# A change to a kernel

A Trainium2 kernel in Tile for eight cores. Each change is traced through the code before it is run; then its result is given, and at the end why.

## The inputs

From the reference program:

~~~python
D_MODEL = 1024
BATCH = 1
SEQ = 512
DEPTH = 1
DIFF_HEADS = 4
DIFF_QK_DIM = 64
DIFF_V_DIM = 2 * DIFF_QK_DIM
DIFF_WIDTH = DIFF_HEADS * DIFF_V_DIM
MOBA_HEADS = 8
MOBA_HEAD_DIM = 64
MOBA_WIDTH = MOBA_HEADS * MOBA_HEAD_DIM
MOBA_BLOCK = 256
MOBA_TOPK = 3
MOBA_Q_CHUNK = 16
MIX_WIDTH = DIFF_WIDTH + MOBA_WIDTH
IN_WIDTH = 4 * DIFF_WIDTH + 4 * MOBA_WIDTH
N_BUCKETS = 32
MAX_DISTANCE = 128
N_BIAS_HEADS = DIFF_HEADS + MOBA_HEADS
Q_BLOCK = 128
NORM_EPS = 1e-6
SUBLN_EPS = 1e-5
NEG = -1e30
kernel_name = "hymba_diff_moba_hybrid"
_drawn_inputs = setup_float32
def setup_float32(seed: int = 0) -> dict:
    key = jax.random.key(0)
    ks = jax.random.split(key, 8)
    x = jax.random.normal(ks[0], (BATCH, SEQ, D_MODEL), jnp.float32)
    norm_pre_g = 1.0 + 0.02 * jax.random.normal(ks[1], (DEPTH, D_MODEL), jnp.float32)
    w_in = jax.random.normal(ks[2], (DEPTH, D_MODEL, IN_WIDTH), jnp.float32) * D_MODEL ** -0.5
    diff_lambda = 0.1 * jax.random.normal(ks[3], (DEPTH, 4, DIFF_QK_DIM), jnp.float32)
    diff_subln_g = 1.0 + 0.02 * jax.random.normal(ks[4], (DEPTH, DIFF_V_DIM), jnp.float32)
    w_out = jax.random.normal(ks[5], (DEPTH, MIX_WIDTH, D_MODEL), jnp.float32) * MIX_WIDTH ** -0.5
    norm_post_g = 1.0 + 0.02 * jax.random.normal(ks[6], (DEPTH, D_MODEL), jnp.float32)
    rel_bias = 0.2 * jax.random.normal(ks[7], (N_BUCKETS, N_BIAS_HEADS), jnp.float32)
    return {"x": x, "norm_pre_g": norm_pre_g, "w_in": w_in, "diff_lambda": diff_lambda,
            "diff_subln_g": diff_subln_g, "w_out": w_out, "norm_post_g": norm_post_g,
            "rel_bias": rel_bias}
def setup_float32(seed=0):
    import zlib
    import numpy as np
    out = dict(_drawn_inputs(seed))
    spreads = {}
    factors = {'diff_lambda': 8.0, 'diff_subln_g': 4.119, 'norm_post_g': 3.88}
    for name, (base, spread) in spreads.items():
        noise = np.random.default_rng([zlib.crc32(name.encode()), seed]).standard_normal(out[name].shape)
        drawn = base * np.exp(spread * noise) if base else spread * noise
        out[name] = __import__('jax').numpy.asarray(drawn.astype(out[name].dtype))
    for name, factor in factors.items():
        out[name] = (out[name] * factor).astype(out[name].dtype)
    return out
def setup_inputs():
    return {k: jnp.asarray(v).astype(jnp.bfloat16) for k, v in setup_float32(0).items()}
~~~

## The kernel

This version passes the check below.

~~~python
import math
import numpy as np
from concourse import bass, mybir
F32 = mybir.dt.float32
BF16 = mybir.dt.bfloat16
ALU = mybir.AluOpType
ACT = mybir.ActivationFunctionType
GROUPS = [list(range(8))]
NEG = -1.0e30
N_BUCKETS, MAX_DISTANCE = 32, 128
def input_shard_spec():
    return {"w_in": (None, None, "core_a")}
def _bucket(n):
    n = np.maximum(n, 0)
    exact = N_BUCKETS // 2
    nf = np.maximum(n, 1).astype(np.float32)
    large = exact + (
        np.log(nf / np.float32(exact), dtype=np.float32)
        / np.float32(math.log(MAX_DISTANCE / exact))
        * np.float32(N_BUCKETS - exact)
    ).astype(np.int32)
    return np.where(n < exact, n, np.minimum(large, N_BUCKETS - 1))
def _bias_table():
    dist = np.arange(255, -128, -1)
    t = np.zeros((33, 383), np.float32)
    ok = dist >= 0
    t[_bucket(dist)[ok], np.nonzero(ok)[0]] += 1.0
    t[31, ok] -= 1.0
    t[32, ~ok] = 1.0
    return t
def _role_table():
    t = np.zeros((8, 27), np.float32)
    for r in range(8):
        diff = r < 4
        t[r, :3] = [-0.5, 1.0, 0.0] if diff else [0.0, 0.0, 1.0]
        for c in range(2):
            t[r, 3 + 12 * c + (r if diff else 2 * r - 4 + c)] = 1.0
    return t
def kernel(tc, ins, outs):
    with (
        tc.sbuf_pool(name="const", bufs=1) as cp,
        tc.sbuf_pool(name="work", bufs=2) as wp,
        tc.psum_pool(name="psA", bufs=5) as psA,
        tc.psum_pool(name="psP", bufs=2) as psP,
        tc.psum_pool(name="psO", bufs=1) as psO,
        tc.manual_schedule(),
    ):
        hT = [cp.tile([128, 2, 4, 8, 32], BF16, name=f"hT{c}") for c in range(2)]
        oT = [cp.tile([128, 8, 32], BF16, name=f"oT{c}") for c in range(2)]
        gat = [cp.tile([128, 8, 256], BF16, name=f"gat{c}") for c in range(2)]
        with tc.collective(
            replica_groups=GROUPS, shared_outs=[t[:] for t in hT + oT + gat], sems=8
        ) as cc:
            _body(tc, ins, outs[0], cp, wp, psA, psP, psO, cc, hT, oT, gat)
def _body(tc, ins, out, cp, wp, psA, psP, psO, cc, hT, oT, gat):
    nc = tc.nc
    x, w_in, w_out = ins["x"], ins["w_in"], ins["w_out"]
    bias_tab = nc.inline_tensor(_bias_table(), name="bias_tab")
    role_tab = nc.inline_tensor(_role_table(), name="role_tab")
    LAM0 = 0.8 - 0.6 * math.exp(0.0)
    AX = mybir.AxisListType.X
    def const(value, name, dtype=F32, shape=(128, 1)):
        t = cp.tile(list(shape), dtype, name=name)
        nc.vector.memset(t[:], value)
        return t
    xt = cp.tile([128, 2, 256], BF16, name="xt")
    w = cp.tile([128, 8, 4, 128], BF16, name="w")
    wo = cp.tile([128, 8, 1024], BF16, name="wo")
    w_view = w_in[0].rearrange("(n p h) (i c) -> p n (h i) c", n=4, h=2, i=4)
    def load_w(eng, col, n):
        eng.dma_start(
            out=w[:, 2 * n : 2 * n + 2].rearrange("p h i c -> p (h i) c"),
            in_=w_view[:, n, :, bass.ds(col, 128)],
        )
    nc.scalar.preload_act_table_set("natural_log_exp_and_others")
    pid_s = nc.sync.partition_id()
    pid_a = nc.scalar.partition_id()
    x_view = x[0].rearrange("(c r) (n f) -> n r c f", c=2, n=4)
    row0 = nc.sync.snap(pid_s * 32)
    nc.sync.dma_start(out=xt[:, 0, :], in_=x_view[:, bass.ds(row0, 32), 0, :])
    row_a = nc.scalar.snap(pid_a * 32)
    nc.scalar.dma_start(out=xt[:, 1, :], in_=x_view[:, bass.ds(row_a, 32), 1, :])
    col_a = nc.scalar.snap((pid_a % 4) * 128)
    load_w(nc.scalar, col_a, 0)
    g_pre = cp.tile([128, 8], BF16, name="g_pre")
    nc.sync.dma_start(
        out=g_pre[:].rearrange("p (n h) -> p n h", h=2),
        in_=ins["norm_pre_g"][0].rearrange("(n p h) -> p n h", n=4, h=2),
        allow_slow_non_contiguous=True,
    )
    col_s = nc.sync.snap((pid_s % 4) * 128)
    load_w(nc.sync, col_s, 1)
    role = cp.tile([128, 27], F32, name="role")
    nc.sync.dma_start(out=role[:], in_=role_tab[bass.ds(pid_s, 1), :].broadcast_to([128, 27]))
    relb = cp.tile([32, 12], BF16, name="relb")
    nc.sync.dma_start(out=relb[:], in_=ins["rel_bias"][:, :])
    btab = cp.tile([33, 383], F32, name="btab")
    nc.sync.dma_start(out=btab[:], in_=bias_tab[:])
    load_w(nc.sync, col_s, 2)
    ones = const(1.0, "ones", BF16, (128, 128))
    one = const(1.0, "one")
    ident = cp.tile([128, 128], BF16, name="ident")
    nc.gpsimd.affine_select(
        out=ident[:], in_=ones[:], pattern=[[-1, 128]], compare_op=ALU.is_equal,
        fill=0.0, base=0, channel_multiplier=1,
    )
    junkw = const(0.0, "junkw", BF16, (128, 512))
    eps6 = const(1e-6, "eps6")
    eps5 = const(1e-5, "eps5")
    mean = const(1.0 / 128.0, "mean", BF16, (128, 128))
    relb16 = cp.tile([33, 2], BF16, name="relb16")
    nc.vector.memset(relb16[32:33, :], NEG)
    qz = [cp.tile([128, 2, 256], BF16, name=f"qz{c}") for c in range(2)]
    for c in range(2):
        nc.vector.memset(qz[c][64:128, 0, :], 0.0)
        nc.vector.memset(qz[c][0:64, 1, :], 0.0)
    id32 = cp.tile([128, 32], F32, name="id32")
    nc.vector.tensor_reduce(
        out=id32[:], in_=ident[:].rearrange("p (n a) -> p a n", n=4), axis=AX, op=ALU.add
    )
    comb = cp.tile([128, 4, 32], BF16, name="comb")
    nc.vector.tensor_scalar(
        out=comb[:], in0=id32[:].unsqueeze(1).broadcast_to([128, 4, 32]),
        scalar1=1.0 / 1024.0, scalar2=None, op0=ALU.mult,
    )
    comb2 = comb[:].rearrange("p n a -> p (n a)")
    def heat(k, n=512):
        for _ in range(k):
            hw = psO.tile([128, 512], F32, name="o")
            nc.tensor.matmul(hw[:, 0:n], lhsT=ones[:], rhs=junkw[:, 0:n], start=True, stop=True)
    def power(name, ss, eps, expo):
        t = wp.tile(list(ss.shape), F32, name=name + "_t")
        nc.scalar.activation(t[:], ss, ACT.Ln, bias=eps[:])
        r = wp.tile(list(ss.shape), F32, name=name + "_r")
        nc.scalar.activation(r[:], t[:], ACT.Exp, scale=expo)
        return r
    heat(5)
    ssx = wp.tile([128, 2], BF16, name="ssx")
    junk = wp.tile([128, 2, 256], F32, name="xj")
    with nc.allow_low_precision(reason="partial sums of squares feed a bf16 matmul"):
        nc.scalar.activation(junk[:, 0, :], xt[:, 0, :], ACT.Square, accum_out=ssx[:, 0:1])
        nc.vector.tensor_tensor_reduce(
            out=junk[:, 1, :], in0=xt[:, 1, :], in1=xt[:, 1, :], scale=1.0, scalar=0.0,
            op0=ALU.mult, op1=ALU.add, accum_out=ssx[:, 1:2],
        )
    sx = psA.tile([128, 2], F32, name="bank")
    nc.tensor.matmul(sx[:], lhsT=comb2, rhs=ssx[:], start=True, stop=True)
    heat(1, 256)
    rx = power("rx", sx[:], eps6, -0.5)
    hs = [cp.tile([128, 2, 4, 32], BF16, name=f"hs{c}") for c in range(2)]
    tps = []
    for c in range(2):
        dx = wp.tile([128, 128], BF16, name="dx")
        nc.vector.tensor_scalar(
            out=dx[:], in0=ident[:], scalar1=rx[:, c : c + 1], scalar2=None, op0=ALU.mult
        )
        tp = psP.tile([128, 2, 128], F32, name="pt")
        tps.append(tp)
        for hh in range(2):
            nc.tensor.matmul(
                tp[:, hh, :], lhsT=xt[:, c, hh::2], rhs=dx[:],
                start=(hh == 0), stop=True, skip_group_check=True,
            )
    def share(c):
        nc.vector.tensor_tensor(
            out=hs[c][:], in0=tps[c][:].rearrange("p h (n a) -> p h n a", n=4),
            in1=g_pre[:].rearrange("p (n h) -> p h n", h=2).unsqueeze(3).broadcast_to([128, 2, 4, 32]),
            op=ALU.mult,
        )
        dst = hT[c][:].rearrange("p h n r a -> p (h n) r a")
        inc = cc.remote_dma_broadcast_einops(
            dst, hs[c][:].rearrange("p h n a -> p (h n) a"),
            remote_sem=cc.sems[c], repeat="R p f a -> S p f R a",
        )
        cc.wait_inc(cc.sems[c], inc, acquire=[dst])
    share(0)
    nc.vector.tensor_copy(w[0:1, 6:8, 0, 0:1], hs[0][0:1, :, 0, 0:1])
    load_w(nc.sync, col_s, 3)
    pick = wp.tile([32, 2, 12], F32, name="pick")
    nc.vector.tensor_tensor(
        out=pick[:], in0=relb[:].unsqueeze(1).broadcast_to([32, 2, 12]),
        in1=role[0:32, 3:27].rearrange("p (c h) -> p c h", c=2), op=ALU.mult,
    )
    with nc.allow_low_precision(reason="one of the twelve terms is nonzero"):
        nc.vector.tensor_reduce(out=relb16[0:32, :], in_=pick[:], axis=AX, op=ALU.add)
    share(1)
    btab16 = cp.tile([33, 383], BF16, name="btab16")
    nc.scalar.copy(btab16[:], btab[:])
    heat(4)
    vp = psA.tile([2, 383], F32, name="bank")
    nc.tensor.matmul(vp[:], lhsT=relb16[:], rhs=btab16[:], start=True, stop=True)
    vec = cp.tile([2, 383], BF16, name="vec")
    nc.scalar.copy(vec[:], vp[:])
    bS = cp.tile([128, 2, 256], BF16, name="bS")
    for c in range(2):
        src = vec[c : c + 1, 127:128]
        nc.scalar.dma_start(
            out=bS[:, c, :], in_=bass.AP(src.tensor, src.offset, [src.ap[0], [-1, 128], [1, 256]])
        )
    heat(2, 256)
    lamp = cp.tile([128, 4, 64], BF16, name="lamp")
    nc.sync.dma_start(out=lamp[:], in_=ins["diff_lambda"][0:1].broadcast_to([128, 4, 64]))
    subg = cp.tile([128, 1], BF16, name="subg")
    nc.sync.dma_start(
        out=subg[:], in_=ins["diff_subln_g"][0:1, :].rearrange("o p -> p o"),
        allow_slow_non_contiguous=True,
    )
    gpost = cp.tile([128, 256], BF16, name="gpost")
    for n in range(4):
        nc.sync.dma_start(
            out=gpost[32 * n : 32 * n + 32, :],
            in_=ins["norm_post_g"][0:1, 256 * n : 256 * n + 256].broadcast_to([32, 256]),
        )
    expo, flag, nflag = (role[:, k : k + 1] for k in range(3))
    lprod = cp.tile([128, 2, 64], F32, name="lprod")
    nc.gpsimd.tensor_tensor(out=lprod[:], in0=lamp[:, 0::2, :], in1=lamp[:, 1::2, :], op=ALU.mult)
    lsum = cp.tile([128, 2], F32, name="lsum")
    nc.vector.tensor_reduce(out=lsum[:], in_=lprod[:], axis=AX, op=ALU.add)
    lexp = cp.tile([128, 2], F32, name="lexp")
    nc.scalar.activation(lexp[:], lsum[:], ACT.Exp)
    ml = cp.tile([128, 1], F32, name="ml")
    nc.gpsimd.tensor_tensor(out=ml[:], in0=lexp[:, 1:2], in1=lexp[:, 0:1], op=ALU.subtract)
    nc.gpsimd.tensor_scalar(
        out=ml[:], in0=ml[:], scalar1=-LAM0, scalar2=flag, op0=ALU.add, op1=ALU.mult
    )
    nc.gpsimd.tensor_tensor(out=ml[:], in0=ml[:], in1=nflag, op=ALU.add)
    gscale = cp.tile([128, 1], F32, name="gscale")
    nc.gpsimd.tensor_scalar(
        out=gscale[:], in0=subg[:], scalar1=1.0 - LAM0, scalar2=flag, op0=ALU.mult, op1=ALU.mult
    )
    nc.gpsimd.tensor_tensor(out=gscale[:], in0=gscale[:], in1=nflag, op=ALU.add)
    nc.vector.tensor_copy(wo[0:1, :, 0:1], hT[0][0:1, 0, 0, :, 0:1])
    for t in range(8):
        nc.sync.dma_start(out=wo[:, t], in_=w_out[0, 128 * t : 128 * t + 128, :])
    kT = [cp.tile([128, 256], BF16, name=f"kT{c}") for c in range(2)]
    v1 = [cp.tile([128, 2, 2, 128], BF16, name=f"v1{c}") for c in range(2)]
    gate = [cp.tile([128, 256], F32, name=f"gate{c}") for c in range(2)]
    ogT = [cp.tile([128, 256], BF16, name=f"ogT{c}") for c in range(2)]
    fin = [cp.tile([128, 256], BF16, name=f"fin{c}") for c in range(2)]
    st = {}
    def hrow(c, k):
        return hT[c][:, k % 2, k // 2].rearrange("p r a -> p (r a)")
    def proj_qk(c, ks=range(8)):
        if 0 in ks:
            st["qk", c] = psA.tile([128, 2, 256], F32, name="bank")
        qk = st["qk", c]
        for k in ks:
            for sec in (1, 0):
                nc.tensor.matmul(
                    qk[:, sec, :], lhsT=w[:, k, sec, :], rhs=hrow(c, k),
                    start=(k == 0 and sec == 1), stop=(k == 7), skip_group_check=True,
                )
    def keep_qk(c):
        qk = st.pop(("qk", c))
        nc.scalar.copy(kT[c][:], qk[:, 1, :])
        nc.scalar.activation(qz[c][0:64, 0, :], qk[0:64, 0, :], ACT.Copy, scale=0.125)
        nc.vector.tensor_scalar(
            out=qz[c][64:128, 1, :], in0=qk[64:128, 0, :], scalar1=0.125, scalar2=None, op0=ALU.mult
        )
    def proj_v(c, ks=range(8)):
        if 0 in ks:
            st["vg", c] = psA.tile([128, 2, 256], F32, name="bank")
        vg = st["vg", c]
        for k in ks:
            for b in range(2):
                nc.tensor.matmul(
                    vg[:, 0, 128 * b : 128 * b + 128],
                    lhsT=hrow(c, k)[:, 128 * b : 128 * b + 128], rhs=w[:, k, 2, :],
                    start=(k == 0 and b == 0), stop=(k == 7), skip_group_check=True,
                )
    def keep_v(c):
        v = st["vg", c][:, 0, :].rearrange("p (b h e) -> p b h e", b=2, h=2)
        nc.scalar.activation(v1[c][:, :, 0, 0:64], v[:, :, 0, :], ACT.Copy)
        nc.scalar.activation(v1[c][:, :, 0, 64:128], v[:, :, 1, :], ACT.Copy, scale=flag)
        nc.vector.tensor_scalar(
            out=v1[c][:, :, 1, 0:64], in0=v[:, :, 0, :], scalar1=flag, scalar2=None, op0=ALU.mult
        )
        nc.vector.tensor_copy(v1[c][:, :, 1, 64:128], v[:, :, 1, :])
    def proj_g(c, ks=range(8)):
        vg = st["vg", c]
        for k in ks:
            nc.tensor.matmul(
                vg[:, 1, :], lhsT=w[:, k, 3, :], rhs=hrow(c, k),
                start=False, stop=(k == 7), skip_group_check=True,
            )
    def keep_g(c):
        z = st.pop(("vg", c))[:, 1, :]
        e = wp.tile([128, 256], F32, name="ge")
        nc.scalar.activation(e[:], z, ACT.Exp, scale=-1.0)
        l = wp.tile([128, 256], F32, name="gl")
        nc.scalar.activation(l[:], e[:], ACT.Ln, bias=one[:])
        sg = wp.tile([128, 256], F32, name="gs")
        nc.scalar.activation(sg[:], l[:], ACT.Exp, scale=-1.0)
        st["zg", c] = (z, sg)
    def gates(c):
        z, sg = st.pop(("zg", c))
        nc.vector.scalar_tensor_tensor(
            out=gate[c][:], in0=z, scalar=gscale[:, 0:1], in1=sg[:], op0=ALU.mult, op1=ALU.mult
        )
    def scores(i):
        n = 128 * (i + 1)
        ch, b0 = i // 2, 128 * (i % 2)
        if i < 2:
            bank = psA.tile([128, 2, n], F32, name="bank")
            s = [bank[:, c, :] for c in range(2)]
        else:
            bank = None
            s = [psA.tile([128, 512], F32, name="bank")[:, 0:n] for c in range(2)]
        st["s", i] = (bank, s)
        for c in range(2):
            for kc in range(ch + 1):
                m = min(256, n - 256 * kc)
                nc.tensor.matmul(
                    s[c][:, 256 * kc : 256 * kc + m], lhsT=qz[ch][:, c, b0 : b0 + 128],
                    rhs=kT[kc][:, 0:m], start=(kc == 0 and (c == 0 or i > 1)), stop=False,
                    skip_group_check=True,
                )
            m = min(256, n)
            nc.tensor.matmul(
                s[c][:, n - m : n], lhsT=ident[:], rhs=bS[:, c, 256 - m : 256], start=False, stop=True,
                skip_group_check=True,
            )
    def soft(i):
        n = 128 * (i + 1)
        bank, s = st.pop(("s", i))
        nm = wp.tile([128, 2], F32, name="nm")
        sums = wp.tile([128, 2], F32, name="sums")
        p = wp.tile([128, 2, 512], BF16, name="p")
        st["p", i] = (p, sums)
        if bank is not None:
            nc.vector.tensor_reduce(out=nm[:], in_=bank[:], axis=AX, op=ALU.max, negate=True)
        for c in range(2):
            if bank is None:
                nc.vector.tensor_reduce(
                    out=nm[:, c : c + 1], in_=s[c], axis=AX, op=ALU.max, negate=True
                )
            nc.scalar.activation(
                p[:, c, 0:n], s[c], ACT.Exp, bias=nm[:, c : c + 1], accum_out=sums[:, c : c + 1]
            )
    def norm(i):
        p, sums = st.pop(("p", i))
        rec = wp.tile([128, 2], F32, name="rec")
        dg = wp.tile([128, 2, 128], BF16, name="dg")
        st["pd", i] = (p, dg)
        for c in range(2):
            nc.vector.reciprocal(rec[:, c : c + 1], sums[:, c : c + 1])
            nc.vector.tensor_scalar(
                out=dg[:, c, :], in0=ident[:], scalar1=rec[:, c : c + 1],
                scalar2=ml[:, 0:1] if c else 1.0, op0=ALU.mult, op1=ALU.mult,
            )
    def turn(i, engines):
        p, dg = st.pop(("pd", i))
        pts = wp.tile([128, 4, 2, 128], BF16, name="pts")
        st["pts", i] = pts
        for j0, eng in zip(range(0, i + 1, 2), engines):
            j1 = min(j0 + 2, i + 1)
            pt = psP.tile([128, 2, 2, 128], F32, name="pt")
            for c in range(2):
                for j in range(j0, j1):
                    nc.tensor.matmul(
                        pt[:, j - j0, c, :], lhsT=p[:, c, 128 * j : 128 * j + 128], rhs=dg[:, c, :],
                        start=(j == j0 and c == 0), stop=True, skip_group_check=True,
                    )
            if eng == "D":
                nc.vector.tensor_copy(pts[:, j0:j1], pt[:, 0 : j1 - j0])
            else:
                nc.scalar.copy(pts[:, j0:j1], pt[:, 0 : j1 - j0])
    def mix(i):
        ch, b0 = i // 2, 128 * (i % 2)
        pts = st.pop(("pts", i))
        if i % 2 == 0:
            st["o", ch] = psO.tile([128, 512], F32, name="o")
        a = st["o", ch][:, b0 : b0 + 128]
        for j in range(i + 1):
            for c in range(2):
                nc.tensor.matmul(
                    a, lhsT=v1[j // 2][:, j % 2, c, :], rhs=pts[:, j, c, :],
                    start=(j == 0 and c == 0), stop=(j == i and c == 1), skip_group_check=True,
                )
    def rms(ch, b0, m):
        o = st["o", ch]
        a, ms = o[:, b0 : b0 + m], o[:, 256 + b0 : 256 + b0 + m]
        sq = wp.tile([128, m], BF16, name="sq")
        nc.scalar.activation(sq[:], a, ACT.Square)
        nc.tensor.matmul(ms, lhsT=mean[:], rhs=sq[:], start=True, stop=True, skip_group_check=True)
        x1 = wp.tile([128, m], F32, name="x1")
        nc.vector.tensor_tensor(out=x1[:], in0=a, in1=gate[ch][:, b0 : b0 + m], op=ALU.mult)
        rs = power("rs", ms, eps5, expo)
        st["r", ch, b0] = (x1, rs, m)
    def gated(ch, b0):
        x1, rs, m = st.pop(("r", ch, b0))
        nc.vector.tensor_tensor(out=ogT[ch][:, b0 : b0 + m], in0=x1[:], in1=rs[:], op=ALU.mult)
    def swap(ph):
        inc = cc.remote_dma_broadcast_einops(
            oT[ph][:], ogT[ph][:], remote_sem=cc.sems[2 + ph], rearrange="R p (S a) -> S p R a",
        )
        cc.wait_inc(cc.sems[2 + ph], inc, acquire=[oT[ph][:]])
    def project_out(ph):
        y = psA.tile([128, 512], F32, name="bank")
        st["y", ph] = y
        for r in range(8):
            for n in range(4):
                nc.tensor.matmul(
                    y[32 * n : 32 * n + 32, 0:256], lhsT=oT[ph][:, r, :],
                    rhs=wo[:, r, 256 * n : 256 * n + 256], start=(r == 0), stop=(r == 7),
                    tile_position=(0, 32 * n),
                )
    def close(ph):
        y = st.pop(("y", ph))
        ysq = wp.tile([128, 256], BF16, name="yj")
        ssy = wp.tile([128, 1], BF16, name="ssy")
        with nc.allow_low_precision(reason="partial sums of squares feed a bf16 matmul"):
            nc.scalar.activation(ysq[:], y[:, 0:256], ACT.Square, accum_out=ssy[:])
        yg = wp.tile([128, 256], F32, name="yg")
        nc.vector.tensor_tensor(out=yg[:], in0=y[:, 0:256], in1=gpost[:], op=ALU.mult)
        nc.tensor.matmul(y[:, 256:257], lhsT=comb2, rhs=ssy[:], start=True, stop=True)
        ry = power("ry", y[:, 256:257], eps6, -0.5)
        o_view = out[0].rearrange("(h r a) c -> h a r c", h=2, r=8)
        nc.vector.scalar_tensor_tensor(
            out=fin[ph][:], in0=yg[:], scalar=ry[:, 0:1], in1=xt[:, ph, :], op0=ALU.mult, op1=ALU.add
        )
        for half in range(2):
            part = slice(64 * half, 64 * half + 64)
            sem = cc.sems[4 + 2 * ph + half]
            inc = cc.remote_dma_broadcast_einops(
                gat[ph][part], fin[ph][part], remote_sem=sem, repeat="R p f -> S p R f"
            )
            cc.wait_inc(sem, inc, acquire=[gat[ph][part]])
            for n in (2 * half, 2 * half + 1):
                nc.sync.dma_start(
                    out=o_view[ph, :, :, 256 * n : 256 * n + 256], in_=gat[ph][32 * n : 32 * n + 32]
                )
    early, late = range(6), range(6, 8)
    proj_qk(0, early)
    proj_v(0, early)
    proj_g(0, early)
    proj_qk(0, late)
    keep_qk(0)
    proj_v(0, late)
    proj_g(0, late)
    keep_v(0)
    scores(0)
    soft(0)
    scores(1)
    soft(1)
    proj_qk(1)
    norm(0)
    norm(1)
    keep_qk(1)
    turn(0, "D")
    turn(1, "A")
    proj_v(1)
    scores(2)
    keep_v(1)
    keep_g(0)
    soft(2)
    scores(3)
    mix(0)
    mix(1)
    gates(0)
    rms(0, 0, 256)
    soft(3)
    gated(0, 0)
    swap(0)
    norm(2)
    proj_g(1)
    turn(2, "DA")
    norm(3)
    keep_g(1)
    mix(2)
    project_out(0)
    gates(1)
    turn(3, "DA")
    rms(1, 0, 128)
    mix(3)
    close(0)
    gated(1, 0)
    rms(1, 128, 128)
    gated(1, 128)
    swap(1)
    project_out(1)
    close(1)
~~~

## The check

Each version is built for the chip and then run in the instruction-level simulator with its race detector on. The run must end, and the outputs must be finite and agree with the reference within bounds. A version can fail by a data race, a semaphore race, a deadlock, NaN or inf, wrong values, a read of memory that it has not written, or a refusal by the build. The simulator fills memory that was never written with NaN and refuses most reads of bytes that still belong to an earlier tile. Tile gives a tile its slot at its first write; tiles of one tag take their slots in the order in which the code first writes them, while other ready work may be reordered; a deadlock over slots is found when the kernel is built. The race detector takes semaphore waits and drains, with what follows from them, as order. Queue order serves between TensorE's matmuls and transposes, except in the row-tile case below; on another engine it does not order a compute instruction's write after an earlier compute instruction's read, whatever the distance. It also counts as data races, when nothing orders them, two engines on one PSUM bank and 32-partition quadrant, reads included; two matmuls from different row tiles of one tiling mode into one bank and quadrant; and two Pool instructions in which different Q7 cores both read or both write the same 16 partitions, the cores being counted from each operand's start partition. A wait on an engine's compute instruction covers its earlier compute instructions. Most reads of SBUF or PSUM bytes last written under another tensor's name are refused, padding included.

## Change 1, to the kernel above

~~~diff
--- before.py
+++ after.py
@@ -64,39 +64,33 @@
         nc.vector.memset(t[:], value)
         return t
     xt = cp.tile([128, 2, 256], BF16, name="xt")
-    w = cp.tile([128, 8, 4, 128], BF16, name="w")
+    w = cp.tile([128, 4, 8, 128], BF16, name="w")
     wo = cp.tile([128, 8, 1024], BF16, name="wo")
-    w_view = w_in[0].rearrange("(n p h) (i c) -> p n (h i) c", n=4, h=2, i=4)
-    def load_w(eng, col, n):
-        eng.dma_start(
-            out=w[:, 2 * n : 2 * n + 2].rearrange("p h i c -> p (h i) c"),
-            in_=w_view[:, n, :, bass.ds(col, 128)],
-        )
+    w_view = w_in[0].rearrange("(t p) (i c) -> p t i c", p=128, i=4)
+    def load_w(eng, col, sec):
+        eng.dma_start(out=w[:, sec], in_=w_view[:, :, sec, bass.ds(col, 128)])
     nc.scalar.preload_act_table_set("natural_log_exp_and_others")
     pid_s = nc.sync.partition_id()
     pid_a = nc.scalar.partition_id()
     x_view = x[0].rearrange("(c r) (n f) -> n r c f", c=2, n=4)
     row0 = nc.sync.snap(pid_s * 32)
-    nc.sync.dma_start(out=xt[:, 0, :], in_=x_view[:, bass.ds(row0, 32), 0, :])
-    row_a = nc.scalar.snap(pid_a * 32)
-    nc.scalar.dma_start(out=xt[:, 1, :], in_=x_view[:, bass.ds(row_a, 32), 1, :])
+    for c in range(2):
+        nc.sync.dma_start(out=xt[:, c, :], in_=x_view[:, bass.ds(row0, 32), c, :])
     col_a = nc.scalar.snap((pid_a % 4) * 128)
-    load_w(nc.scalar, col_a, 0)
+    load_w(nc.scalar, col_a, 1)
     g_pre = cp.tile([128, 8], BF16, name="g_pre")
     nc.sync.dma_start(
-        out=g_pre[:].rearrange("p (n h) -> p n h", h=2),
-        in_=ins["norm_pre_g"][0].rearrange("(n p h) -> p n h", n=4, h=2),
+        out=g_pre[:], in_=ins["norm_pre_g"][0].rearrange("(t p) -> p t", p=128),
         allow_slow_non_contiguous=True,
     )
+    load_w(nc.scalar, col_a, 0)
     col_s = nc.sync.snap((pid_s % 4) * 128)
-    load_w(nc.sync, col_s, 1)
     role = cp.tile([128, 27], F32, name="role")
     nc.sync.dma_start(out=role[:], in_=role_tab[bass.ds(pid_s, 1), :].broadcast_to([128, 27]))
     relb = cp.tile([32, 12], BF16, name="relb")
     nc.sync.dma_start(out=relb[:], in_=ins["rel_bias"][:, :])
     btab = cp.tile([33, 383], F32, name="btab")
     nc.sync.dma_start(out=btab[:], in_=bias_tab[:])
-    load_w(nc.sync, col_s, 2)
     ones = const(1.0, "ones", BF16, (128, 128))
     one = const(1.0, "one")
     ident = cp.tile([128, 128], BF16, name="ident")
@@ -124,9 +118,9 @@
         scalar1=1.0 / 1024.0, scalar2=None, op0=ALU.mult,
     )
     comb2 = comb[:].rearrange("p n a -> p (n a)")
+    hw = psO.tile([128, 512], F32, name="o")
     def heat(k, n=512):
         for _ in range(k):
-            hw = psO.tile([128, 512], F32, name="o")
             nc.tensor.matmul(hw[:, 0:n], lhsT=ones[:], rhs=junkw[:, 0:n], start=True, stop=True)
     def power(name, ss, eps, expo):
         t = wp.tile(list(ss.shape), F32, name=name + "_t")
@@ -134,36 +128,33 @@
         r = wp.tile(list(ss.shape), F32, name=name + "_r")
         nc.scalar.activation(r[:], t[:], ACT.Exp, scale=expo)
         return r
-    heat(5)
-    ssx = wp.tile([128, 2], BF16, name="ssx")
-    junk = wp.tile([128, 2, 256], F32, name="xj")
+    hs = [cp.tile([128, 2, 4, 32], BF16, name=f"hs{c}") for c in range(2)]
+    heat(6)
+    ssx = [wp.tile([128, 1], BF16, name=f"ssx{c}") for c in range(2)]
     with nc.allow_low_precision(reason="partial sums of squares feed a bf16 matmul"):
-        nc.scalar.activation(junk[:, 0, :], xt[:, 0, :], ACT.Square, accum_out=ssx[:, 0:1])
+        xj = wp.tile([128, 256], F32, name="xj")
+        nc.scalar.activation(xj[:], xt[:, 0, :], ACT.Square, accum_out=ssx[0][:])
+        xj = wp.tile([128, 256], F32, name="xj")
         nc.vector.tensor_tensor_reduce(
-            out=junk[:, 1, :], in0=xt[:, 1, :], in1=xt[:, 1, :], scale=1.0, scalar=0.0,
-            op0=ALU.mult, op1=ALU.add, accum_out=ssx[:, 1:2],
-        )
-    sx = psA.tile([128, 2], F32, name="bank")
-    nc.tensor.matmul(sx[:], lhsT=comb2, rhs=ssx[:], start=True, stop=True)
-    heat(1, 256)
-    rx = power("rx", sx[:], eps6, -0.5)
-    hs = [cp.tile([128, 2, 4, 32], BF16, name=f"hs{c}") for c in range(2)]
-    tps = []
+            out=xj[:], in0=xt[:, 1, :], in1=xt[:, 1, :], scale=1.0, scalar=0.0,
+            op0=ALU.mult, op1=ALU.add, accum_out=ssx[1][:],
+        )
     for c in range(2):
+        sx = psP.tile([128, 512], F32, name="pt")
+        nc.tensor.matmul(sx[:, 256:257], lhsT=comb2, rhs=ssx[c][:], start=True, stop=True)
+        heat(1, 256)
+        rx = power("rx", sx[:, 256:257], eps6, -0.5)
         dx = wp.tile([128, 128], BF16, name="dx")
         nc.vector.tensor_scalar(
-            out=dx[:], in0=ident[:], scalar1=rx[:, c : c + 1], scalar2=None, op0=ALU.mult
-        )
-        tp = psP.tile([128, 2, 128], F32, name="pt")
-        tps.append(tp)
+            out=dx[:], in0=ident[:], scalar1=rx[:, 0:1], scalar2=None, op0=ALU.mult
+        )
         for hh in range(2):
             nc.tensor.matmul(
-                tp[:, hh, :], lhsT=xt[:, c, hh::2], rhs=dx[:],
-                start=(hh == 0), stop=True, skip_group_check=True,
-            )
-    def share(c):
+                sx[:, 128 * hh : 128 * hh + 128], lhsT=xt[:, c, 128 * hh : 128 * hh + 128],
+                rhs=dx[:], start=(hh == 0), stop=True, skip_group_check=True,
+            )
         nc.vector.tensor_tensor(
-            out=hs[c][:], in0=tps[c][:].rearrange("p h (n a) -> p h n a", n=4),
+            out=hs[c][:], in0=sx[:, 0:256].rearrange("p (h n a) -> p h n a", h=2, n=4),
             in1=g_pre[:].rearrange("p (n h) -> p h n", h=2).unsqueeze(3).broadcast_to([128, 2, 4, 32]),
             op=ALU.mult,
         )
@@ -173,8 +164,8 @@
             remote_sem=cc.sems[c], repeat="R p f a -> S p f R a",
         )
         cc.wait_inc(cc.sems[c], inc, acquire=[dst])
-    share(0)
-    nc.vector.tensor_copy(w[0:1, 6:8, 0, 0:1], hs[0][0:1, :, 0, 0:1])
+    nc.vector.tensor_copy(w[0:1, 2:4, 0, 0:1], hs[1][0:1, :, 0, 0:1])
+    load_w(nc.sync, col_s, 2)
     load_w(nc.sync, col_s, 3)
     pick = wp.tile([32, 2, 12], F32, name="pick")
     nc.vector.tensor_tensor(
@@ -183,10 +174,9 @@
     )
     with nc.allow_low_precision(reason="one of the twelve terms is nonzero"):
         nc.vector.tensor_reduce(out=relb16[0:32, :], in_=pick[:], axis=AX, op=ALU.add)
-    share(1)
     btab16 = cp.tile([33, 383], BF16, name="btab16")
     nc.scalar.copy(btab16[:], btab[:])
-    heat(4)
+    heat(2)
     vp = psA.tile([2, 383], F32, name="bank")
     nc.tensor.matmul(vp[:], lhsT=relb16[:], rhs=btab16[:], start=True, stop=True)
     vec = cp.tile([2, 383], BF16, name="vec")
@@ -197,7 +187,7 @@
         nc.scalar.dma_start(
             out=bS[:, c, :], in_=bass.AP(src.tensor, src.offset, [src.ap[0], [-1, 128], [1, 256]])
         )
-    heat(2, 256)
+    heat(2)
     lamp = cp.tile([128, 4, 64], BF16, name="lamp")
     nc.sync.dma_start(out=lamp[:], in_=ins["diff_lambda"][0:1].broadcast_to([128, 4, 64]))
     subg = cp.tile([128, 1], BF16, name="subg")
@@ -240,19 +230,22 @@
     st = {}
     def hrow(c, k):
         return hT[c][:, k % 2, k // 2].rearrange("p r a -> p (r a)")
-    def proj_qk(c, ks=range(8)):
-        if 0 in ks:
-            st["qk", c] = psA.tile([128, 2, 256], F32, name="bank")
-        qk = st["qk", c]
-        for k in ks:
-            for sec in (1, 0):
-                nc.tensor.matmul(
-                    qk[:, sec, :], lhsT=w[:, k, sec, :], rhs=hrow(c, k),
-                    start=(k == 0 and sec == 1), stop=(k == 7), skip_group_check=True,
-                )
-    def keep_qk(c):
+    def proj_k(c):
+        qk = psA.tile([128, 2, 256], F32, name="bank")
+        st["qk", c] = qk
+        for k in range(8):
+            nc.tensor.matmul(
+                qk[:, 1, :], lhsT=w[:, 1, k, :], rhs=hrow(c, k), start=(k == 0), stop=(k == 7),
+                skip_group_check=True,
+            )
+        nc.scalar.copy(kT[c][:], qk[:, 1, :])
+    def proj_q(c):
         qk = st.pop(("qk", c))
-        nc.scalar.copy(kT[c][:], qk[:, 1, :])
+        for k in range(8):
+            nc.tensor.matmul(
+                qk[:, 0, :], lhsT=w[:, 0, k, :], rhs=hrow(c, k), start=False, stop=(k == 7),
+                skip_group_check=True,
+            )
         nc.scalar.activation(qz[c][0:64, 0, :], qk[0:64, 0, :], ACT.Copy, scale=0.125)
         nc.vector.tensor_scalar(
             out=qz[c][64:128, 1, :], in0=qk[64:128, 0, :], scalar1=0.125, scalar2=None, op0=ALU.mult
@@ -265,7 +258,7 @@
             for b in range(2):
                 nc.tensor.matmul(
                     vg[:, 0, 128 * b : 128 * b + 128],
-                    lhsT=hrow(c, k)[:, 128 * b : 128 * b + 128], rhs=w[:, k, 2, :],
+                    lhsT=hrow(c, k)[:, 128 * b : 128 * b + 128], rhs=w[:, 2, k, :],
                     start=(k == 0 and b == 0), stop=(k == 7), skip_group_check=True,
                 )
     def keep_v(c):
@@ -280,7 +273,7 @@
         vg = st["vg", c]
         for k in ks:
             nc.tensor.matmul(
-                vg[:, 1, :], lhsT=w[:, k, 3, :], rhs=hrow(c, k),
+                vg[:, 1, :], lhsT=w[:, 3, k, :], rhs=hrow(c, k),
                 start=False, stop=(k == 7), skip_group_check=True,
             )
     def keep_g(c):
@@ -430,53 +423,49 @@
                 nc.sync.dma_start(
                     out=o_view[ph, :, :, 256 * n : 256 * n + 256], in_=gat[ph][32 * n : 32 * n + 32]
                 )
-    early, late = range(6), range(6, 8)
-    proj_qk(0, early)
-    proj_v(0, early)
-    proj_g(0, early)
-    proj_qk(0, late)
-    keep_qk(0)
-    proj_v(0, late)
-    proj_g(0, late)
-    keep_v(0)
+    proj_k(0)
+    proj_q(0)
+    proj_k(1)
     scores(0)
     soft(0)
     scores(1)
     soft(1)
-    proj_qk(1)
+    proj_q(1)
     norm(0)
     norm(1)
-    keep_qk(1)
+    proj_v(0)
+    keep_v(0)
+    scores(2)
+    scores(3)
     turn(0, "D")
     turn(1, "A")
+    soft(2)
     proj_v(1)
-    scores(2)
-    keep_v(1)
-    keep_g(0)
-    soft(2)
-    scores(3)
     mix(0)
     mix(1)
+    proj_g(0)
+    soft(3)
+    keep_v(1)
+    norm(2)
+    turn(2, "DA")
+    keep_g(0)
     gates(0)
     rms(0, 0, 256)
-    soft(3)
+    norm(3)
     gated(0, 0)
     swap(0)
-    norm(2)
+    turn(3, "DA")
     proj_g(1)
-    turn(2, "DA")
-    norm(3)
+    mix(2)
     keep_g(1)
-    mix(2)
-    project_out(0)
-    gates(1)
-    turn(3, "DA")
     rms(1, 0, 128)
     mix(3)
-    close(0)
+    gates(1)
     gated(1, 0)
     rms(1, 128, 128)
+    project_out(0)
     gated(1, 128)
     swap(1)
+    close(0)
     project_out(1)
     close(1)
~~~

### Trace

1. The diff, hunk by hunk.
   - `w` becomes [128, 4, 8, 128], indexed (section, row tile). `w_view` uses `(t p)`, and `load_w` takes a section.
   - Both halves of `xt` load on sync. `g_pre` uses `(t p) -> p t`. Scalar loads sections 1 and 0.
   - `hw` is allocated once, tag "o" of `psO`.
   - `ssx` splits into two [128, 1] tiles, and `xj` into two tiles of one tag. `sx` moves from `psA` to tag "pt" of `psP` and also holds the transposes. `share` is inlined per `c`.
   - The ordering copy into `w` now names sections 2:4, and sections 2 and 3 load on sync after it. `heat` counts change.
   - `proj_qk`/`keep_qk` become `proj_k`/`proj_q`. The V and G projections index `w` in the new order.
   - The calls at the end of `_body` are reordered.

2. Contraction index: do x, g and w still agree? Row tile t and partition p mean model index 128t+p.
   - `xt` partition 32n+r holds columns 256n+f. `lhsT=xt[:, c, 128 * hh : 128 * hh + 128]` gives f = 128hh+p, so the index is 128(2n+hh)+p, i.e. t = 2n+hh.
   - `g_pre[p, t]` viewed as `(n h)` has t = 2n+h.
   - `hrow(c, k)` takes h = k%2 and n = k//2, so t = k.
   - For k=0, 5 and 7 the (n,h) pairs are (0,0), (2,1) and (3,1), giving t = 0, 5 and 7. All three agree.

3. `w` writers: scalar writes sections 1 and 0, sync writes 2 and 3. The source `w_view[:, :, sec, ...]` is [128, 8, 128], and so is `w[:, sec]`. The copy `w[0:1, 2:4, 0, 0:1]` is [1, 2, 1], as is `hs[1][0:1, :, 0, 0:1]`. Both loads follow and overwrite the two marked elements. Every section has a writer before `proj_k(0)`.

4. The `sx` bank: [128, 512] F32 is 2 KiB, one bank. The first matmul writes column 256. ACT reads it, Exp makes `rx`, DVE makes `dx`, and only then can the transposes run, because they read `dx`. Does the start at hh=0 damage column 256? The Trainium skill's PSUM page says the first-matmul flag clears bits, not data, over the bank, and column 256 has already been read. At hh=1, columns 128:256 have clear bits, so the write overwrites. DVE then reads 0:256, all of it written. No fault here.

5. Sums and norms: each `ssx[c]` is a [128, 1] bf16 accumulator inside `allow_low_precision`. The two `xj` tiles fit two buffers. `rx[:, 0:1]` matches the [128, 1] shape that `power` allocates.

6. `hw`: one tile for all `heat` calls, last used at `heat(2)` after the `bS` loads. `mix(0)` is the next to want tag "o" (one buffer). Nothing touches `hw` later, so its slot is released in time.

7. `proj_k`/`proj_q`: the start at k=0 in section 1 clears the whole bank's bits. Section 0 then begins with `start=False` on clear bits, overwrites at k=0 and adds to k=7. The ACT copy of section 1 lies between PE writes of one tile, and dependencies within one tile's bank are serialized across engines. `qk1` waits through `scores(0)` and `scores(1)`, which use other tiles, so its bits survive to `proj_q(1)`.

8. Tag "bank", five slots. First writes run vp, qk0, qk1, s0, s1, vg0, s2a, s2b, s3a, s3b, vg1, y0, y1. At `scores(3)` the live set is vg0, s2a, s2b, s3a, s3b: exactly five, since qk1 ended in `proj_q(1)` and s0 and s1 in their `soft` calls. vg1 needs a slot after `soft(2)`, which precedes `proj_v(1)` and releases s2a and s2b. y0 comes after s3a and s3b are read. No cycle over slots.

9. Two-buffer tags. p2 needs p0, last read in `turn(0)`, before `soft(2)`. p3 needs p1, last read in `turn(1)`. pts2 needs pts0, read by `mix(0)` before `turn(2)`. pts3 needs pts1, read by `mix(1)` before `turn(3)`. dg2 and dg3 need `turn(0)` and `turn(1)`. The o1 tile at `mix(2)` needs o0, whose last accesses are in `rms(0, 0, 256)`. All releases come earlier in the code.

10. `vg` halves: `keep_v(0)` reads section 0 before `proj_g(0)` writes section 1 with `start=False`. The start in `proj_v(0)` cleared those columns' bits, so the first G matmul overwrites. vg0 lives until `gates(0)`. The same holds for chunk 1.

11. The moved gate calls: who writes `gate[c]` before its reader? For chunk 0 the order is `keep_g(0)`, `gates(0)`, `rms(0, 0, 256)`, which is sound. For chunk 1 the new order is `mix(2)`, `keep_g(1)`, `rms(1, 0, 128)`, `mix(3)`, `gates(1)`, `gated(1, 0)`.

12. Does `rms` read the gate itself, or only `gated`? `rms` contains `nc.vector.tensor_tensor(out=x1[:], in0=a, in1=gate[ch][:, b0 : b0 + m], op=ALU.mult)`. With ch=1, b0=0, m=128 it reads `gate[1][:, 0:128]`. `gated` multiplies only `x1` by `rs`.

13. Is there any other writer of `gate[1]`? The tile is created in the list over `c` with no memset. The only store is `out=gate[c][:]` in `gates`, and `gates(1)` comes after the read. `keep_g(1)` writes only `ge`, `gl` and `gs`. Could scheduling hoist the write? In traced order the read comes first, so the dependency is a write after a read and holds the write back. The tile has not even had the first write that gives it a slot. The passing code had `gates(1)` before `rms(1, 0, 128)`, and this change removes that order.

14. Remaining places: `rms(1, 128, 128)` follows `gates(1)` and is sound. `project_out(0)` follows `swap(0)` with its acquire. `close(0)` after `swap(1)` uses sems 4 and 5, separate from 2 and 3.

15. Weighing: layouts, banks, slots and exchanges hold up. The read of `gate[1]` before its only write happens on every schedule and on every core. Either the build or the simulator is expected to meet it as a read of never-written memory. NaN in the second half of the rows would be the consequence if nothing refused the read.

Verdict before the run: it reads memory that it has not written, or goes out of bounds (chance of passing: 2 in 100).

### Result

The version read memory that it had not written, or went out of bounds.

~~~text
concourse.bass_interp.WorkerFailure: Worker process crashed during simulation: 1 (exit code 1), 2 (exit code 1), 3 (exit code 1), 4 (exit code 1), 5 (exit code 1), 6 (exit code 1), 7 (exit code 1), 8 (exit code 1)
Worker 1 raised RuntimeError: Attempt to read data for sbuf tensor gate1_264 (id: 60) accessed memory that's uninitialized
(The other workers' errors are in this exception's `raised`, and on stderr.)
~~~

## Trying a fix

Step 13 found this fault: `gate1_264` in worker 1's message is `gate[1]`, read by `rms(1, 0, 128)` before `gates(1)` writes it. A repair has to put `gates(1)` after `keep_g(1)`, which supplies its inputs, and before that `rms`. Chunk 0 already has this order.

~~~diff
--- before.py
+++ after.py
@@ -459,7 +459,7 @@
     mix(2)
     keep_g(1)
+    gates(1)
     rms(1, 0, 128)
     mix(3)
-    gates(1)
     gated(1, 0)
     rms(1, 128, 128)
~~~

With the move, all 256 columns of `gate[1]` are written before either `rms` of chunk 1 reads them. `z` and `sg` are ready after `keep_g(1)`, and the bank of `vg1` is released earlier, so the five slots of tag "bank" gain room. The remaining risk is a fault in the new layout or reordered calls that the first error hid. A recount of slots, accumulation bits and row indices shows none, so a pass is likely. Chance of passing: 90 in 100.

The patched version passed the check.

The patched version passed in the simulator and was not run on a chip. The patch cures the fault: the write of `gate[1]` now precedes both of its readers. It gives up only the later place of `gates(1)`, behind `mix(3)`; the rest of change 1 stays, and no hunk of it was tested alone. Of the inputs of `gates(1)`, "which supplies its inputs" holds for `z` and `sg`; `gscale` is computed earlier.

## Why change 1 failed

The deciding rule, that unwritten memory may as a rule not be read, comes from the check. Before the change the traced order `gates(1)`, then `rms(1, 0, 128)`, protected the read: it made a read after a write, which Tile keeps. The fault would reach a chip as well: by the code, `x1` would be formed from whatever bytes lay in SBUF, and it feeds `ogT[1]` columns 0:128 and so the output. Not run on a chip.

The trace in hindsight. The forecast before the run was right. Steps 11 to 13 decided it, and they hold. Step 15's "second half of the rows" is loose: `swap(1)` sends `ogT[1]` columns 0:128 to cores 0 to 3, so by the code only rows 256 to 383 would carry the NaN. The result settles which way the missing write shows itself: the build went through and the simulator refused the read, which step 15 had left open. The pass of the patched version supports steps 2 to 10 in the simulator only.

To carry over. When calls of helper functions are reordered, list for each helper the tiles its body reads and confirm that the call which first writes them still comes earlier; here `rms`, not `gated`, consumes the gate.
